# A change to a kernel

A Trainium2 kernel in raw Bass. Each change is traced through the code before it is run; then its result is given, and at the end why.

## The inputs

From the reference program:

~~~python
D_MODEL = 1024
BATCH = 1
SEQ = 256
DEPTH = 4
CHUNK = 64
N_MIXERS = 3
EPS = 1e-6
DSA_HEADS = 16
DSA_HEAD_DIM = D_MODEL // DSA_HEADS
IDX_HEADS = 8
IDX_DIM = 64
TOPK_MAX = 256
Q_BLOCK = CHUNK
DSA_IN = 3 * D_MODEL + IDX_HEADS * IDX_DIM + IDX_DIM + IDX_HEADS
NEG_INF = -1e30
RWKV_HEAD = 64
RWKV_HEADS = D_MODEL // RWKV_HEAD
LORA_DECAY = 64
LORA_A = 64
LORA_GATE = 128
GN_EPS = 64e-5
S5_GROUP = 16
S5_GROUPS = D_MODEL // S5_GROUP
S5_STATE = 64
DT_MIN = 1e-3
DT_MAX = 1e-1
D_FF = 2816
CONV_W = 3
N_A = (DEPTH + 2) // 3
N_B = (DEPTH + 1) // 3
N_C = DEPTH // 3
kernel_name = 'hybrid_dsa_rwkv7_s5_convffn'
~~~

The reference program's inputs, by name, type and shape:

~~~text
x: float32 [1, 256, 1024]
norm_mix: float32 [4, 1024]
norm_ffn: float32 [4, 1024]
dsa_w_in: float32 [2, 1024, 3656]
dsa_q_norm: float32 [2, 64]
dsa_k_norm: float32 [2, 64]
dsa_kidx_norm: float32 [2, 64]
dsa_w_out: float32 [2, 1024, 1024]
rwkv_mu: float32 [1, 6, 1024]
rwkv_w_rkv: float32 [1, 3, 1024, 1024]
rwkv_w0: float32 [1, 1024]
rwkv_w1: float32 [1, 1024, 64]
rwkv_w2: float32 [1, 64, 1024]
rwkv_a0: float32 [1, 1024]
rwkv_a1: float32 [1, 1024, 64]
rwkv_a2: float32 [1, 64, 1024]
rwkv_g1: float32 [1, 1024, 128]
rwkv_g2: float32 [1, 128, 1024]
rwkv_k_k: float32 [1, 1024]
rwkv_k_a: float32 [1, 1024]
rwkv_r_k: float32 [1, 16, 64]
rwkv_ln_g: float32 [1, 1024]
rwkv_ln_b: float32 [1, 1024]
rwkv_w_out: float32 [1, 1024, 1024]
s5_a_re: float32 [1, 64, 64]
s5_a_im: float32 [1, 64, 64]
s5_log_step: float32 [1, 64]
s5_b_re: float32 [1, 64, 64, 16]
s5_b_im: float32 [1, 64, 64, 16]
s5_c_re: float32 [1, 64, 16, 64]
s5_c_im: float32 [1, 64, 16, 64]
s5_d: float32 [1, 1024]
s5_w_glu: float32 [1, 1024, 2048]
s5_b_glu: float32 [1, 2048]
ffn_w_up: float32 [4, 1024, 5632]
ffn_conv_w: float32 [4, 3, 5632]
ffn_conv_b: float32 [4, 5632]
ffn_w_down: float32 [4, 2816, 1024]
~~~

## The kernel

This version passes the check below. Parts that the changes do not touch are left out, as marked.

~~~python
from contextlib import ExitStack
import numpy as np
import concourse.bass as bass
from concourse import mybir
ALU = mybir.AluOpType
ACT = mybir.ActivationFunctionType
AX_X = mybir.AxisListType.X
F32 = mybir.dt.float32
F32R = mybir.dt.float32r
P = 128
D = 1024
T = 256
DEPTH = 4
DC = D // P
TT = T // P
# ... lines 16 to 19 left out
IDX_HEADS = 8
# ... lines 21 to 23 left out
FC = F // P
MASKED = -1e30
TAKEN = -3e38
TILE = 256
# ... lines 28 to 38 left out
S5_L = 8
S5_N = T // S5_L
S5_G = 64
S5_C = 16
S5_H = S5_G // 2
S5_Q = S5_H // 4
TWO_PI = 6.283185307179586
PAR = {}
# ... lines 47 to 55 left out
    PAR[_name] = (_n, _rows)
    _n += _rows
PAR_ROWS = _n
PAR_BLOCKS = -(-PAR_ROWS // P)
# ... lines 60 to 66 left out
class Marks:
    def __init__(self, sem):
        self.sem, self.n = sem, 0
    def mark(self, ins):
        ins.then_inc(self.sem, 1)
        self.n = self.n + 1
        return self.n
class Plan:
    def __init__(self):
        self.tiles = []
# ... lines 77 to 80 left out
        self.half = {}
        self.slot_dmas = [0] * NSLOT
        self.fills = [0] * NBANK
        self.bank = {}
# ... lines 85 to 95 left out
    def fill(self, key, bank):
        self.fills[bank] += 1
        self.bank[key] = (bank, self.fills[bank])
# ... lines 99 to 107 left out
    for L in layers:
# ... lines 109 to 138 left out
def trunk(nc, A, out, layers=(0, 1, 2, 3)):
    plan = make_plan(layers)
    ctx = ExitStack()
    with ctx:
        sems = {}
        def sem(*name):
            if name not in sems:
                sems[name] = ctx.enter_context(nc.semaphore("_".join(str(x) for x in name)))
            return sems[name]
        def sb(name, *shape):
            return ctx.enter_context(nc.sbuf_tensor(name, [P, *shape], F32))
        xT = sb("xT", DC, T)
        ring = sb("ring", NSLOT, SLOT)
        par = sb("par", PAR_BLOCKS * P)
        ident = sb("ident", P)
        mean_all = sb("mean_all", P)
        mean_head = sb("mean_head", P)
        sum_head = sb("sum_head", P)
# ... lines 157 to 162 stand in the diff
        chunk_decay = sb("chunk_decay", DC, NCH)
        causal = sb("causal", P)
        half_pi = sb("half_pi", 1)
        eps = sb("eps", 3)
        area_at = -(-nc.sbuf_base // 64) * 64
        def placed(name, slot, shape, dtype=F32R):
            return nc.alloc_sbuf_tensor_at(name, [P, *shape], dtype, offset=area_at + int(slot * 2048) * 4)
        work = placed("work", 0, [20, 2048], F32)
# ... lines 171 to 178 left out
        psum = ctx.enter_context(nc.psum_tensor("psum", [P, 8, 512], F32))
        banks = [psum[:, i, :] for i in range(8)]
        def slot_view(s, a, b):
            return work[:, s, 0:a * b].rearrange("p (a b) -> p a b", a=a)
        def col(name, i=0, r=0):
            i += PAR[name][0]
            return par[:, i:i + 1] if isinstance(r, int) else par[:, bass.ds(r * ROUND + i, 1)]
        def bank_of(key):
            return banks[plan.bank[key][0]]
        def wait_full(eng, key, more=0):
# ... lines 189 to 206 left out
        hT = slot_view(16, DC, T)
        sq = [slot_view(8, DC, T), slot_view(13, DC, T)]
        def updates(L, ffn=0):
            return 4 * (1 + 2 * layers.index(L) + ffn)
        freed = {}
        for L in layers:
# ... lines 213 to 276 left out
        def round_weights(act, key, *blocks, r=0):
            n = plan.split[key]
            w = landed(act, key, r)
            for b in blocks or range(2):
                if n >= NSPLIT:
                    (wait_used if b else wait_half)(act, plan.split_tiles[n - NSPLIT], r)
                raw, high, _ = split_part(key, b, w)
                act.activation(high, raw, ACT.Copy).then_inc(sem("w_rounded", b), 1)
        def rest_of_weights(eng, key, b, r=0):
            n = plan.split[key]
            w = ring[:, plan.tile[key][1], :].rearrange("p (k n) -> p k n", n=TILE)
            raw, high, low = split_part(key, b, w)
# ... lines 289 to 313 left out
        def round_early(act, n, m):
# ... lines 315 to 317 left out
            for c in (2 * m, 2 * m + 1):
                act.activation(early_parts[n % 2][0][:, c, :], xT[:, c, :], ACT.Identity,
                               scale=gain_col(n, c)).then_inc(sem("early_rounded"), 1)
# ... lines 321 to 361 left out
        def norm_scale(dve, n, gain, L, then=lambda c: None):
# ... lines 363 to 381 left out
        def norm_index(L, ffn):
            return 2 * layers.index(L) + ffn
        def wait_h(eng, n, c=DC - 1):
            eng.wait_ge(sem("h_ready"), DC * n + c + 1)
        def wait_split_h(pe, n, c=DC - 1):
            pe.wait_ge(sem("h_split"), DC * h_splits(n) + c + 1)
        def project(pe, key, x, ready=None, halfway=None):
            wait_free(pe, key)
            parts = {}
            for k, b in chunks_and_blocks(DC, ready):
# ... lines 392 to 397 left out
                out_, start, stop = bank_of(key)[:, b * T:(b + 1) * T], k == 0 and (b == 0 or not ready), k == DC - 1
# ... lines 399 to 423 left out
        def add_residual(dve, L, s):
            for m in range(4):
# ... lines 426 to 429 left out
                dve.tensor_tensor(pair, pair, bank_of((L, s, m))[:, :].rearrange("p (a b) -> p a b", a=2),
                                  ALU.add).then_inc(sem("x_ready"), 1)
# ... lines 432 to 435 left out
        def add_down(dve, L):
            for m in range(4):
# ... lines 438 to 444 stand in the diff
                pair = xT[:, 2 * m:2 * m + 2, :]
                sums = psum[:, DOWN_BANKS[m]:DOWN_BANKS[m] + 2, :]
# ... lines 447 to 449 left out
                dve.tensor_tensor(pair, pair, sums[:, :, 0:T], ALU.add).then_inc(sem("x_ready"), 1)
# ... lines 451 to 464 left out
        def send(sp, key, pieces, r=0):
            slot = plan.tile[key][1]
            wait_slot(sp, key, r)
            dst = ring[:, slot, :].rearrange("p (k n) -> p k n", n=TILE)
# ... lines 469 to 522 left out
        def before_s5(L):
            return L + 1 in layers and (L + 1) % 3 == 2
# ... lines 525 to 582 left out
        def mlp_act(act, L):
# ... lines 584 to 586 left out
            def pair(j, r):
                if j == 0:
                    ahead(round_weights, act, (L, "up", 1))
                for h in range(2):
# ... lines 591 to 596 left out
                    for b in range(2):
                        c = h * FC + 2 * j + b
                        act.activation(conv[:, j % 3, h, b, :], bank_of(key)[:, b * T:(b + 1) * T], ACT.Identity,
                                       bias=col("ffn_conv_b", c + L * 2 * FC, r),
                                       scale=col("ffn_conv_w", c + (L * 3 + 2) * 2 * FC, r)).then_inc(sem("tap2_done"), 1)
# ... lines 602 to 618 left out
        def at(c, r, n=2):
# ... lines 620 to 637 left out
        def scale_bank(dve, key, done, out_=None):
# ... lines 639 to 701 left out
        HG = 4
# ... lines 703 to 778 left out
            def turn(u):
                qt, g, nk = unit(u)
                pe.wait_ge(sem("prob_normed"), u + 1 + since("prob_normed", L))
                if u:
                    pe.wait_ge(sem("pt_copied"), before(u) + since("pt_copied", L))
                for i in range(HG * nk):
                    mm = pe.transpose(banks[4 + i // 4][:, (i % 4) * P:(i % 4 + 1) * P],
                                      prob[:, u % 2, i * P:(i + 1) * P], ident[:, :])
                mm.then_inc(sem("pt_full"), 1)
# ... lines 788 to 816 left out
                pe.wait_ge(sem("par_ready"), 3)
# ... lines 818 to 979 left out
        def dsa_dve(dve, L):
            j = L // 3
            step = vector_step
            def then(ins):
                dve.wait_ge(step.sem, step.mark(ins))
# ... lines 985 to 1083 left out
            for g in range(GROUPS):
# ... lines 1085 to 1087 left out
                dve.tensor_tensor(pair, banks[VALUE_BANK[g]][:, :], high.bitcast(F32), ALU.subtract).then_inc(sem("o_split"), 1)
# ... lines 1089 to 1100 left out
        big = flat[:, 0:4 * 2048].rearrange("p (h s t) -> p h s t", h=DC, s=4)
        PT_all = flat[:, 0:4 * 2048].rearrange("p (h z) -> p h z", h=DC)[:, :, 0:2 * NCH * HALF].rearrange(
# ... lines 1103 to 1109 stand in the diff
        hidden = work[:, 7, 0:512]
        csum, e_prev, e_in, e_neg = (slot_view(i, DC, T) for i in (17, 18, 19, 13))
        kk, kk_sq = slot_view(5, DC, T), slot_view(8, DC, T)
# ... lines 1113 to 1118 left out
        AT, KA, KR, BR, BN = range(5)
        MM = [group(p, 0, 2560).rearrange("p (w h s t) -> p w h s t", w=4, h=2, t=CH) for p in (0, 1)]
# ... lines 1121 to 1160 left out
        def strip(i):
            return slice(CH * i, CH * (i + 1))
        def tokens(w, i):
            t = w % 2 * P + i * CH
# ... lines 1165 to 1170 stand in the diff
            def lora_first():
                key = (L, "lora1", 0)
# ... lines 1173 to 1252 left out
            def products(s):
                def run(G):
                    if s == 1:
                        pe.wait_ge(sem("nat_done"), 4 * (G + 1))
                    for w in range(4):
                        for i in range(2):
                            hp, c = 2 * G + w // 2, tokens(w, i)
                            a_at, r_at = hp * 4 * T + c.start, 4 * 2048 + hp * T + c.start
                            for h in range(2):
                                r = half_rows(h)
                                both = flat[r, a_at:a_at + 2 * (r_at - a_at)].rearrange("p (x c) -> p x c", x=2)[:, :, 0:CH]
                                mm = pe.matmul(bank4(G)[2 * h + s - 1][strip(i), w * P:(w + 1) * P], big[r, hp, s, c], both,
                                               start=True, stop=True)
                    mm.then_inc(sem("products_full"), 1)
                return run
# ... lines 1268 to 1415 left out
                spread(q)
            for m in range(4):
# ... lines 1418 to 1423 stand in the diff
                act.activation(dst, bank_of((L, s, i))[:, :].rearrange("p (a b) -> p a b", a=2),
                               ACT.Copy).then_inc(sem("rkv_ready"), 1)
            def sigmoids(s, dst, b0):
                for i in range(4):
                    key = (L, s, i)
                    wait_full(act, key)
                    for b in range(2):
                        act.activation(dst[:, 2 * i + b, :], bank_of(key)[:, b * T:(b + 1) * T], ACT.Sigmoid,
                                       bias=col(b0, 2 * i + b)).then_inc(sem("wa_ready"), 1)
# ... lines 1433 to 1531 left out
        def rwkv_pool(pool, L):
# ... lines 1533 to 1548 left out
            for c in range(DC):
                pool.tensor_scalar(gT[:, c, :], gT[:, c, :], col("rwkv_ln_g", c), None, ALU.mult).then_inc(sem("gates_done"), 1)
# ... lines 1551 to 1556 left out
        def rwkv_dve(dve, L):
            step = vector_step
# ... lines 1559 to 1579 stand in the diff
            dve.wait_ge(sem("mixed"), 6 * DC)
            dve.wait_ge(sem("rkv_ready"), 4)
# ... lines 1582 to 1593 left out
            for c in range(DC):
                ins = dve.tensor_tensor_scan(csum[:, c, :], chunk_reset[:, :], sg[:, c, :], 0.0, ALU.mult, ALU.add)
                if c < DC - 1:
                    ins.then_inc(step.sem, 1)
                    step.n += 1
            ins.then_inc(sem("csum_done"), 1)
            dve.wait_ge(sem("csum_done"), 1)
            dve.tensor_tensor(e_prev[:, :, :], csum[:, :, :], sg[:, :, :], ALU.subtract).then_inc(sem("csum_done"), 1)
# ... lines 1602 to 1635 left out
            def mask_products(part):
                def run(G):
                    p = G % 2
                    dve.wait_ge(sem("products_full"), 6 * (G // 2) + 2 * part + G % 2 + 1)
                    for h in range(2):
                        bank = group_banks(G)[:, 2 * h + part % 2, :]
                        if part < 2:
                            dst = MM[p][:, :, h, AT:BR + 1:3, :] if part == 0 else MM[p][:, :, h, KA:KR + 1, :]
                            src, mask = bank.rearrange("p (w s t) -> p w s t", w=4, s=2), blocks[:, 0:2, :].unsqueeze(1)
                            mask = mask.to_broadcast([P, 4, 2, CH])
                        else:
                            dst, src = Tm[p][:, :, h], bank[:, 0:T].rearrange("p (x t n) -> p t x n", x=2, t=TT)
# ... lines 1648 to 1740 left out
        GW = S5_L * S5_C
        QG = S5_Q * GW
        FB, GC = (flat[:, i * 8192:(i + 1) * 8192].rearrange("p (q r g z) -> p q r g z", q=4, r=2, z=GW) for i in (0, 1))
        TZ = FB
        h_tok = work[:, 9, :].rearrange("p (h g s c) -> p h g s c", h=2, s=S5_L, c=S5_C)
        y_tok = work[:, 8, :].rearrange("p (h s g c) -> p h s g c", h=2, s=S5_L, c=S5_C)
        u_all = work[:, 10, :].rearrange("p (q h g n) -> p q h g n", q=4, h=2, n=S5_N)
        FT = work[:, 11, :].rearrange("p (i g r h q) -> p i g r h q", i=4, g=2, r=2, q=HALF)
        b_raw, c_raw = (work[:, 12, i * 1024:(i + 1) * 1024].rearrange("p (r g c) -> p r g c", r=2, c=S5_C) for i in (0, 1))
        V_all = work[:, 9, :].rearrange("p (q r z) -> p q r z", q=4, r=2)
        grid = [work[:, 13, i * 1024:(i + 1) * 1024].rearrange("p (g n) -> p g n", n=S5_N) for i in (0, 1)]
# ... lines 1752 to 1761 stand in the diff
        glu_gate = work[:, 4, :].rearrange("p (i t) -> p i t", t=T)
        glu_out = work[:, 5, 0:1024].rearrange("p (i t) -> p i t", t=T)
        def small(i, n=1):
            return work[:, 6, i * S5_H:(i + n) * S5_H]
        def table(i, n):
            return small(i, n).rearrange("p (k g) -> p k g", g=S5_H)
        A_RE, A_IM, STEP, SIGMA, TH, TURNS, ANGLE, CO_ARG, DEN, B_RE, B_IM, TMP = range(12)
# ... lines 1769 to 1775 stand in the diff
            for i in range(8):
                send_plain(sp, (L, "glu", i), A["s5_w_glu"][0], (i % 2) * D + (i // 2) * TILE)
        def s5_load(pool, L, part):
            if part == 0:
                pool.wait_ge(sem("x_ready"), updates(L) - 4)
            for gh in range(2):
                r, g = half_rows(gh), slice(gh * S5_H, (gh + 1) * S5_H)
                if part == 0:
                    pool.dma_start(work[r, 6, STEP * S5_H:(STEP + 1) * S5_H],
                                   A["s5_log_step"][0:1, g].to_broadcast([HALF, S5_H])).then_inc(sem("s5_in", 0), 16)
                for v, name in enumerate(("re", "im")):
                    if part == 0:
                        pool.dma_start(a_rows[:, v, r], A[f"s5_a_{name}"][0, g]).then_inc(sem("s5_in", 0), 16)
                    if part == 1:
                        pool.dma_start(c_rows[:, v, :, r],
                                       A[f"s5_c_{name}"][0, g].rearrange("(b g) c p -> (g c) b p", b=4)).then_inc(sem("s5_in", 1), 16)
# ... lines 1792 to 1797 stand in the diff
                rest_of_weights(pool, (L, "glu", i), 1)
            for i in range(8):
                ahead(rest_of_weights, pool, (L, "glu", i), 1)
        def s5_exponentials(act, part):
            if part == 0:
                for v in range(2):
                    act.wait_ge(sem("params_turned"), 1 + v + 1)
                    act.activation(c_raw[:, v].rearrange("p g c -> p (g c)"), banks[7 - v][:, :],
                                   ACT.Copy).then_inc(sem("c_ready"), 1)
                act.wait_ge(sem("s5_in", 0), 16 * S5_DMAS[0])
                act.activation(small(STEP), small(STEP), ACT.Exp).then_inc(sem("powers_ready"), 1)
            if part == 1:
                act.wait_ge(sem("angles_ready"), 1)
                for k in range(S5_L):
                    for first, s in ((MAG_N, -1.0), (MAG_P, 1.0)):
                        act.activation(small(first + k), small(SIGMA), ACT.Exp, scale=s * (k + 1)).then_inc(sem("powers_ready"), 1)
                act.wait_ge(sem("angles_ready"), 2)
                size = scalar_step.mark(act.activation(small(CO_ARG), small(ANGLE), ACT.Abs))
                act.activation(small(U_IM), small(ANGLE), ACT.Sin).then_inc(sem("powers_ready"), 1)
                act.wait_ge(scalar_step.sem, size)
                act.activation(small(U_RE), small(CO_ARG), ACT.Sin, bias=half_pi[:, 0:1],
                               scale=-1.0).then_inc(sem("powers_ready"), 1)
        def s5_act(act, L):
            act.wait_ge(sem("x_ready"), updates(L))
# ... lines 1822 to 1849 stand in the diff
                pair = y_s5[:, 2 * m:2 * m + 2, :]
                act.wait_ge(scalar_step.sem, scalar_step.mark(act.activation(pair, pair, ACT.Gelu_apprx_tanh)))
                act.activation(x_high[:, 2 * m:2 * m + 2, :], pair, ACT.Copy).then_inc(sem("gelu_rounded"), 1)
            for m in range(4):
                ahead(round_weights, act, (L, "glu", 2 * m))
                wait_full(act, (L, "glu", 2 * m + 1))
                for b in range(2):
                    c = 2 * m + b
                    act.activation(glu_gate[:, c, :], bank_of((L, "glu", 2 * m + 1))[:, b * T:(b + 1) * T], ACT.Sigmoid,
                                   bias=col("s5_b_glu", DC + c)).then_inc(sem("glu_gate"), 1)
# ... lines 1860 to 1875 left out
        def s5_pe(pe, L):
            n = norm_index(L, 0)
            for gh in range(2):
                wait_h(pe, n, 4 * gh + 3)
                for s in range(S5_L):
                    for q in range(4):
                        x = hT[:, 4 * gh + q, :].rearrange("p (n s) -> p s n", s=S5_L)[:, s, :]
                        at = s % 4 * P
                        mm = pe.matmul(banks[2 * gh + s // 4][strip_n(q), at:at + P], x, ident[:, :], start=True, stop=True)
                mm.then_inc(sem("h_full"), 1)
            for gh in range(2):
                pe.wait_ge(sem("htok_done"), 2 * gh + 2)
# ... lines 1888 to 1901 stand in the diff
                    for v in range(2):
                        at = (2 * e + v) * P
                        mm = pe.transpose(banks[FT_BANKS[i % len(FT_BANKS)]][:, at:at + P], FB[:, q, v, g0 + e], ident[:, :])
# ... lines 1905 to 1919 stand in the diff
                pe.wait_ge(sem("ft_done"), 4 * q + 4)
                if q:
                    pe.wait_ge(sem("v_turned"), q)
                for g in range(S5_Q):
                    for v in range(2):
                        for gh in range(2):
                            at = v * T + g * S5_N
                            mm = pe.matmul(banks[7][half_rows(gh), at:at + S5_N], FT[:, g // 2, g % 2, v, gh],
# ... lines 1928 to 1939 stand in the diff
                for half in range(2):
                    for g in range(half * 4, half * 4 + 4):
                        for v in range(2):
# ... lines 1943 to 1949 stand in the diff
            for q in range(4):
# ... lines 1951 to 1958 stand in the diff
                pe.wait_ge(sem("ytok_done"), 3 + gh)
# ... lines 1960 to 1966 stand in the diff
            for i in range(8):
                project(pe, (L, "glu", i), (x_high, x_low),
                        (lambda c: pe.wait_ge(sem("gelu_split"), c // 2 + 1)) if i == 0 else None)
        def s5_math(dve):
            step = vector_step
            def then(ins):
                dve.wait_ge(step.sem, step.mark(ins))
            def tt(out_, x, y, op):
                then(dve.tensor_tensor(out_, x, y, op))
            def ts(out_, x, a, b, op0, op1):
                then(dve.tensor_scalar(out_, x, a, b, op0, op1))
            def complex_product(re, im, a, b, t):
                tt(t, a[1], b[1], ALU.mult)
                tt(re, a[0], b[0], ALU.mult)
                tt(re, re, t, ALU.subtract)
                tt(t, a[1], b[0], ALU.mult)
# ... lines 1983 to 1995 stand in the diff
                    then(dve.scalar_tensor_tensor(out=small(L8_IM), in0=small(L8_RE), scalar=2.0, in1=small(L8_IM),
                                                  op0=ALU.mult, op1=ALU.mult))
                    tt(small(L8_RE), small(TURNS), small(TMP), ALU.subtract)
# ... lines 1999 to 2037 left out
            if part == 5:
# ... lines 2039 to 2045 stand in the diff
                x, y = (table(v, 1).to_broadcast([P, S5_L, S5_H]) for v in (x, y))
                tt(dst, table(U_RE, S5_L), x, ALU.mult)
# ... lines 2048 to 2050 left out
            if part == 8:
                then(dve.memset(grid[0][:, :, 0:1], 1.0))
                then(dve.memset(grid[1][:, :, 0:1], 0.0))
# ... lines 2054 to 2090 stand in the diff
            def turned_in(q):
# ... lines 2092 to 2132 stand in the diff
                rest_of_weights(dve, (L, "glu", i), 0)
            for c in range(DC):
                gh, q = divmod(c, 4)
                dve.wait_ge(sem("yt_full"), gh + 1)
# ... lines 2137 to 2143 stand in the diff
                dve.wait_ge(sem("gelu_rounded"), m + 1)
                dve.tensor_tensor(x_low[:, pair, :], y_s5[:, pair, :], x_high[:, pair, :].bitcast(F32),
                                  ALU.subtract).then_inc(sem("gelu_split"), 1)
            for m in range(4):
                ahead(rest_of_weights, dve, (L, "glu", 2 * m), 0)
                wait_full(dve, (L, "glu", 2 * m))
                dve.wait_ge(sem("glu_gate"), 2 * m + 2)
                for b in range(2):
                    c = 2 * m + b
                    ins = dve.scalar_tensor_tensor(out=glu_out[:, 2 * (m % 2) + b, :],
# ... lines 2154 to 2158 left out
                ins.then_inc(sem("glu_ready"), 1)
                dve.wait_ge(sem("glu_ready"), m + 1)
                pair = xT[:, 2 * m:2 * m + 2, :]
                dve.tensor_tensor(pair, pair, glu_out[:, 2 * (m % 2):2 * (m % 2) + 2, :],
                                  ALU.add).then_inc(sem("x_ready"), 1)
# ... lines 2164 to 2201 left out
            def then(ins):
                pool.wait_ge(step.sem, step.mark(ins))
# ... lines 2204 to 2223 left out
            def then(ins):
                pool.wait_ge(step.sem, step.mark(ins))
# ... lines 2226 to 2272 left out
        def copy_late_params(dve):
            dve.wait_ge(sem("par_full"), 2)
            for b in range(2):
# ... lines 2276 to 2281 stand in the diff
                dve.tensor_copy(xT[:, 2 * m:2 * m + 2, :].rearrange("p a b -> p (a b)"),
                                banks[m][:, :]).then_inc(sem("x_ready"), 1)
# ... lines 2284 to 2287 left out
            dve.tensor_copy(par[:, 0:EARLY_BLOCKS * P], banks[4][:, 0:EARLY_BLOCKS * P]).then_inc(sem("par_ready"), 1)
# ... lines 2289 to 2298 left out
        def store_act(act):
            for m in range(4):
                act.wait_ge(sem("x_turned"), 4 + m + 1)
                act.activation(out_tok[:, :, 2 * m * P:(2 * m + 2) * P],
                               banks[m][:, :].rearrange("p (b n) -> p b n", b=TT), ACT.Copy).then_inc(sem("out_ready"), 1)
# ... lines 2304 to 2312 left out
            act.wait_ge(sem("par_ready"), 1)
# ... lines 2314 to 2322 left out
            def then(c):
                if c == 3:
                    ahead(rest_of_weights, dve, (L, "i", 0), 0)
                if c == 5:
                    scale_bank(dve, (L, "i", 0), sem("qi_ready"), qiT[:, 0:2, :])
                if c == DC:
                    scale_bank(dve, (L, "i", 1), sem("qi_ready"), qiT[:, 2:4, :])
            return then
        def second_pair(dve, L):
            def then(c):
                if c == 3:
                    ahead(rest_of_weights, dve, (L, "up", 0), 0)
# ... lines 2335 to 2387 left out
        def _(dve):
            load_dve(dve)
            for L in layers:
                if layers.index(L) == 0:
                    start_dve(dve)
                if L % 3 == 0:
                    norm_scale(dve, norm_index(L, 0), "norm_mix", L, queries(dve, L))
# ... lines 2395 to 2400 stand in the diff
                [dsa_dve, rwkv_dve, s5_dve][L % 3](dve, L)
                norm_scale(dve, norm_index(L, 1), "norm_ffn", L, second_pair(dve, L))
# ... lines 2403 to 2418 left out
~~~

## The check

Each version is built for the chip and then run in the instruction-level simulator with its race detector on. The run must end, and the outputs must be finite and agree with the reference within bounds. A version can fail by a data race, a semaphore race, a deadlock, NaN or inf, wrong values, a read of memory that it has not written, or a refusal by the build. The simulator fills memory that was never written with NaN and refuses most reads of bytes that still belong to an earlier tile.

## Change 1, to the kernel above

~~~diff
--- before.py
+++ after.py
@@ -157,6 +157,7 @@
         centre_head = sb("centre_head", P)
         rstd = sb("rstd", T)
         warm = sb("warm", 2 * DEPTH)
+        mu_rest = sb("mu_rest", 6 * DC)
         blocks = sb("blocks", 8, CH)
         chunk_reset = sb("chunk_reset", T)
         head_eye = sb("head_eye", HALF)
@@ -438,7 +439,7 @@
                 for g in range(3):
                     if (m, g) != (3, 2):
                         ahead(rest_of_weights, dve, (L, "down", m, g), 0)
-                    if before_s5(L):
+                    if before_s5(L) and 3 * m + g < LAST_PART:
                         s5_tables(dve, 3 * m + g)
                 for b in range(2):
                     wait_full(dve, (L, "down", m, b))
@@ -1103,7 +1104,6 @@
             "p h (s c j) -> p h s c j", s=2, j=HALF)
         rT, bonus, gT, y0T = (slot_view(i, DC, T) for i in (4, 5, 6, 7))
         y_gated = slot_view(11, DC, T)
-        dh = slot_view(8, DC, T)
         MIXES = "kwagrv"
         mixed = dict(zip(MIXES, (slot_view(i, DC, T) for i in (9, 17, 18, 19, 10, 11))))
         kraw, sg, aT = (slot_view(i, DC, T) for i in (12, 14, 15))
@@ -1165,6 +1165,8 @@
             return slice(t, t + CH)
         def half_rows(h):
             return slice(HALF * h, HALF * h + HALF)
+        def mu_at(s, c):
+            return "rkvwag".index(s) * DC + c
         def rwkv_pe(pe, L):
             def mix_ready(s, c):
                 pe.wait_ge(sem("mixed"), MIXES.index(s) * DC + c + 1)
@@ -1418,6 +1420,16 @@
                 project(pe, (L, "o", m), (x_high, x_low),
                         (lambda c: pe.wait_ge(sem("y_split"), c // 2 + 1)) if m == 0 else None)
         def rwkv_act(act, L):
+            def own_part(s, c):
+                act.activation(mixed[s][:, c, :], hT[:, c, :], ACT.Identity,
+                               scale=mu_rest[:, mu_at(s, c):mu_at(s, c) + 1]).then_inc(sem("own_part"), 1)
+            act.wait_ge(sem("par_ready"), 4)
+            for c in range(DC):
+                wait_h(act, norm_index(L, 0), c)
+                own_part("k", c)
+            for s in MIXES[1:]:
+                for c in range(DC):
+                    own_part(s, c)
             def copy_out(s, i):
                 wait_full(act, (L, s, i))
                 dst = big[:, 2 * i:2 * i + 2, 3, :] if s == "v" else (rT if s == "r" else kraw)[:, 2 * i:2 * i + 2, :]
@@ -1559,21 +1571,17 @@
             n = norm_index(L, 0)
             def then(ins):
                 dve.wait_ge(step.sem, step.mark(ins))
-            def difference(c):
-                wait_h(dve, n, c)
-                step.mark(dve.tensor_tensor(dh[:, c, 1:T], hT[:, c, 0:T - 1], hT[:, c, 1:T], ALU.subtract))
-                step.mark(dve.tensor_scalar(dh[:, c, 0:1], hT[:, c, 0:1], -1.0, None, ALU.mult))
-                return step.n
             def mix(s, c):
-                dve.scalar_tensor_tensor(out=mixed[s][:, c, :], in0=dh[:, c, :],
-                                         scalar=col("rwkv_mu", "rkvwag".index(s) * DC + c),
-                                         in1=hT[:, c, :], op0=ALU.mult, op1=ALU.add).then_inc(sem("mixed"), 1)
+                later = mixed[s][:, c, 1:T]
+                dve.wait_ge(sem("own_part"), MIXES.index(s) * DC + c + 1)
+                dve.scalar_tensor_tensor(out=later, in0=hT[:, c, 0:T - 1], scalar=col("rwkv_mu", mu_at(s, c)),
+                                         in1=later, op0=ALU.mult, op1=ALU.add).then_inc(sem("mixed"), 1)
             def first_mix(c):
-                if c:
-                    made = difference(c - 1)
-                    dve.wait_ge(step.sem, made)
-                    mix("k", c - 1)
+                if c > 1:
+                    wait_h(dve, n, c - 2)
+                    mix("k", c - 2)
             norm_scale(dve, n, "norm_mix", L, first_mix)
+            mix("k", DC - 1)
             for s in MIXES[1:]:
                 for c in range(DC):
                     mix(s, c)
@@ -1752,10 +1760,8 @@
         cos_n, sin_n = (work[:, 13, i * 1024:(i + 1) * 1024].rearrange("p (q z) -> p q z", q=4) for i in (0, 1))
         coef = work[:, 14, 0:1024].rearrange("p (v k g) -> p v k g", v=4, k=S5_L)
         grid_tmp = work[:, 14, 1024:1536]
-        fill_tmp = work[:, 14, 1024:2048]
-        with_cos, with_sin = (work[:, 8, i * 512:(i + 1) * 512].rearrange("p (r z) -> p r z", r=2) for i in (0, 1))
+        with_cos = work[:, 8, 0:512].rearrange("p (r z) -> p r z", r=2)
         decay8 = work[:, 15, 0:1024].rearrange("p (q z) -> p q z", q=4)
-        Z_all = work[:, 15, 1024:2048].rearrange("p (b r z) -> p b r z", b=2, r=2)
         c_rows = flat[:, 11 * 2048 + 512:11 * 2048 + 1536].rearrange("p (r b z) -> p r b z", r=2, b=4)
         a_rows = flat[0:S5_H, 5 * 2048 + 1024:5 * 2048 + 1280].rearrange("p (v z) -> p v z", v=2)
         y_s5 = slot_view(0, DC, T)
@@ -1769,7 +1775,16 @@
         U_RE, U_IM, GROW, MAG_N, MAG_P, L8_RE, L8_IM = 12, 20, 28, 36, 44, 52, 53
         FB_RE, FB_IM, GC_RE, GC_IM = range(4)
         S5_DMAS = (6, 4, 4)
-        FT_BANKS = (4, 5, 6)
+        LAST_PART = 11
+        FT_BANKS = (4, 5)
+        U_BANKS = (4, 5, 7, 0)
+        Y_BANKS = ((0, 1), (4, 5))
+        YT_BANKS = ((2, 3, 6, 7), (0, 1, 4, 5))
+        near_coef = banks[6].rearrange("p (b v k g) -> p b v k g", b=2, v=4, k=S5_L)
+        turned_a, turned_b = (banks[i].rearrange("p (r z) -> p r z", r=2) for i in (2, 3))
+        second_terms = [[work[:, s, a:a + 1024] for s, a in pair] for pair in (((14, 1024), (8, 1024)), ((18, 0), (18, 1024)))]
+        FILLS = 8
+        ON_POOL = FILLS - 1
         def strip_n(q):
             return slice(S5_N * q, S5_N * (q + 1))
         def send_s5(sp, L):
@@ -1792,6 +1807,13 @@
                     if part == 2:
                         pool.dma_start(b_raw[r, v], A[f"s5_b_{name}"][0, g].rearrange("g p c -> p g c")).then_inc(sem("s5_in", 2), 16)
         def s5_pool(pool, L):
+            for f in range(ON_POOL):
+                q, lag = divmod(f, 2)
+                for v in range(2):
+                    out_ = (FB, GC)[lag][:, q, v].rearrange("p g z -> p (g z)")
+                    pool.wait_ge(sem("fill_products"), 4 * f + 2 * v + 2)
+                    pool.tensor_tensor(out_, out_, second_terms[f % 2][v],
+                                       ALU.add if v != lag else ALU.subtract).then_inc(sem("fill_added"), 1)
             for i in range(NSPLIT):
                 if i == 1:
                     pool.wait_ge(sem("x_state"), 4)
@@ -1822,28 +1844,44 @@
             act.activation(decay8.rearrange("p q (g n) -> p (q g) n", n=S5_N),
                            small(MAG_P + S5_L - 1).unsqueeze(2).to_broadcast([P, S5_H, S5_N]),
                            ACT.Copy).then_inc(sem("decay_filled"), 1)
+            def mask_lags(k):
+                q, g0 = k // 2, k % 2 * 4
+                act.wait_ge(sem("lag_full"), k + 1)
+                lags = psum[:, 0:2, :].rearrange("p h (g t c) -> p t h g c", g=4, t=S5_L)
+                for t in range(S5_L):
+                    c = slice(t * S5_C, (t + 1) * S5_C)
+                    act.activation(TZ[:, q, :, g0:g0 + 4, c], lags[:, t], ACT.Identity,
+                                   scale=causal[:, t * S5_C:t * S5_C + 1]).then_inc(sem("lag_masked"), 1)
             for i in range(4):
                 act.wait_ge(sem("h_full"), i // 2 + 1)
                 gh, s = i // 2, slice(i % 2 * 4, i % 2 * 4 + 4)
                 act.activation(h_tok[:, gh, :, s, :].rearrange("p g s c -> p s g c"),
                                banks[i][:, :].rearrange("p (s g c) -> p s g c", s=4, c=S5_C), ACT.Copy).then_inc(sem("htok_done"), 1)
             act.wait_ge(sem("u_full"), 1)
-            for i in range(2):
-                act.activation(u_all[:, 2 * i:2 * i + 2].rearrange("p q h g n -> p q (h g n)"), psum[:, 4 + 2 * i:6 + 2 * i, :],
-                               ACT.Copy).then_inc(sem("u_done"), 1)
+            for q, n in ((0, 2), (2, 1), (3, 1)):
+                act.activation(u_all[:, q:q + n].rearrange("p q h g n -> p q (h g n)"),
+                               psum[:, U_BANKS[q]:U_BANKS[q] + n, :], ACT.Copy).then_inc(sem("u_done"), 1)
             for i in range(16):
                 act.wait_ge(sem("ft_turned"), i + 1)
                 if i >= 4:
                     act.wait_ge(sem("v_full"), i // 4)
                 act.activation(FT[:, i % 4].rearrange("p g r h q -> p (g r h q)"), banks[FT_BANKS[i % len(FT_BANKS)]][:, :],
                                ACT.Copy).then_inc(sem("ft_done"), 1)
-                if i in (9, 11):
-                    round_weights(act, (L, "glu", (i - 9) // 2))
+                if i == 7:
+                    mask_lags(0)
+                    mask_lags(1)
+                if i == 9:
+                    round_weights(act, (L, "glu", 0))
+                if i == 11:
+                    for k in range(2, 6):
+                        mask_lags(k)
+            act.wait_ge(sem("fill_products"), 4 * FILLS + 2)
+            round_weights(act, (L, "glu", 1))
             for half in range(2):
                 act.wait_ge(sem("s5_y_full"), half + 1)
                 for gh in range(2):
                     act.activation(y_tok[:, gh, :, half * 4:half * 4 + 4].rearrange("p s g c -> p g s c"),
-                                   banks[2 * gh + half][:, :].rearrange("p (g s c) -> p g s c", g=4, s=S5_L),
+                                   banks[Y_BANKS[gh][half]][:, :].rearrange("p (g s c) -> p g s c", g=4, s=S5_L),
                                    ACT.Copy).then_inc(sem("ytok_done"), 1)
             for m in range(4):
                 act.wait_ge(sem("ys5_done"), 2 * m + 2)
@@ -1888,14 +1926,14 @@
                 for g in range(S5_Q):
                     for q in range(4):
                         r, at = strip_n(q), gh * T + g * S5_N
-                        mm = pe.transpose(banks[4 + q][:, at:at + S5_N],
+                        mm = pe.transpose(banks[U_BANKS[q]][:, at:at + S5_N],
                                           h_tok[r, gh, g].rearrange("p s c -> p (s c)"), ident[r, r])
             mm.then_inc(sem("u_full"), 1)
-            pe.wait_ge(sem("u_done"), 2)
+            pe.wait_ge(sem("u_done"), 3)
             def turned_table(i):
                 q, g0 = i // 4, i % 4 * 2
                 if i % 4 == 0:
-                    pe.wait_ge(sem("fb_done"), q + 1)
+                    pe.wait_ge(sem("fill_added"), 2 * (2 * q + 1))
                 if i >= len(FT_BANKS):
                     pe.wait_ge(sem("ft_done"), i - len(FT_BANKS) + 1)
                 for e in range(2):
@@ -1905,15 +1943,17 @@
                 mm.then_inc(sem("ft_turned"), 1)
             def lag_tables(k):
                 q, g0 = k // 2, k % 2 * 4
-                if k % 2 == 0:
-                    pe.wait_ge(sem("gc_done"), q + 1)
-                if k >= 2:
-                    pe.wait_ge(sem("toeplitz"), k - 1)
+                if k == 6:
+                    pe.wait_ge(sem("fill_products"), 4 * FILLS + 2)
+                elif k % 2 == 0:
+                    pe.wait_ge(sem("fill_added"), 2 * (2 * q + 2))
+                if k:
+                    pe.wait_ge(sem("lag_masked"), S5_L * min(k, 6) + max(k - 6, 0))
                 for e in range(4):
                     for v in range(2):
                         for gh in range(2):
                             r = half_rows(gh)
-                            mm = pe.matmul(banks[2 * (k % 2) + gh][:, e * GW:(e + 1) * GW], FB[r, q, v, g0 + e],
+                            mm = pe.matmul(banks[gh][:, e * GW:(e + 1) * GW], FB[r, q, v, g0 + e],
                                            GC[r, q, v, g0 + e], start=v == 0, stop=v == 1)
                 mm.then_inc(sem("lag_full"), 1)
             def states(q):
@@ -1928,12 +1968,12 @@
                                            u_all[:, q, gh, g], start=True, stop=True)
                 mm.then_inc(sem("v_full"), 1)
             def from_inputs():
-                pe.wait_ge(sem("toeplitz"), 8)
+                pe.wait_ge(sem("lag_masked"), S5_L * 6 + 2)
                 for g in range(S5_Q):
                     for gh in range(2):
                         for q in range(4):
                             at = g % 4 * GW
-                            pe.matmul(banks[2 * gh + g // 4][strip_n(q), at:at + GW], u_all[:, q, gh, g], TZ[:, q, gh, g],
+                            pe.matmul(banks[Y_BANKS[gh][g // 4]][strip_n(q), at:at + GW], u_all[:, q, gh, g], TZ[:, q, gh, g],
                                       start=g % 4 == 0, stop=False, skip_group_check=True)
             def from_states():
                 pe.wait_ge(sem("x_state"), 4)
@@ -1943,7 +1983,7 @@
                             for q in range(4):
                                 for gh in range(2):
                                     r, at = half_rows(gh), g % 4 * GW
-                                    mm = pe.matmul(banks[2 * gh + g // 4][strip_n(q), at:at + GW],
+                                    mm = pe.matmul(banks[Y_BANKS[gh][g // 4]][strip_n(q), at:at + GW],
                                                    V_all[r, q, v, g * S5_N:(g + 1) * S5_N], GC[r, q, v, g], start=False,
                                                    stop=v == 1, skip_group_check=True)
                     mm.then_inc(sem("s5_y_full"), 1)
@@ -1951,8 +1991,8 @@
                 for i in range(4 * q, 4 * q + 4):
                     turned_table(i)
                 states(q)
-                lag_tables(2 * q)
-                lag_tables(2 * q + 1)
+                for k in ((), (0, 1), (2, 3, 4, 5), (6, 7))[q]:
+                    lag_tables(k)
             from_inputs()
             from_states()
             for gh in range(2):
@@ -1960,7 +2000,7 @@
                 for s in range(S5_L):
                     for q in range(4):
                         r, at = strip_n(q), s * S5_N
-                        mm = pe.transpose(banks[4 * (1 - gh) + q][:, at:at + S5_N],
+                        mm = pe.transpose(banks[YT_BANKS[gh][q]][:, at:at + S5_N],
                                           y_tok[r, gh, s].rearrange("p g c -> p (g c)"), ident[r, r])
                 mm.then_inc(sem("yt_full"), 1)
             pe.wait_ge(sem("ys5_done"), 8)
@@ -1983,13 +2023,18 @@
                 tt(im, a[0], b[1], ALU.mult)
                 tt(im, im, t, ALU.add)
             return then, tt, ts, complex_product
-        def s5_tables(dve, part):
+        def s5_tables(dve, part, halves=(0, 1)):
             then, tt, ts, complex_product = s5_math(dve)
-            def double(have):
+            def double(have, halves=(0, 1)):
                 n = slice(have, 2 * have)
                 factor = [small(x).unsqueeze(2).to_broadcast([P, S5_H, have]) for x in (L8_RE, L8_IM)]
-                complex_product(grid[0][:, :, n], grid[1][:, :, n], [x[:, :, 0:have] for x in grid], factor,
-                                grid_tmp[:, 0:S5_H * have].rearrange("p (g n) -> p g n", n=have))
+                x = [x[:, :, 0:have] for x in grid]
+                t = grid_tmp[:, 0:S5_H * have].rearrange("p (g n) -> p g n", n=have)
+                for half in halves:
+                    dst = grid[half][:, :, n]
+                    tt(t, x[1], factor[1 - half], ALU.mult)
+                    tt(dst, x[0], factor[half], ALU.mult)
+                    tt(dst, dst, t, (ALU.subtract, ALU.add)[half])
                 if 2 * have < S5_N:
                     tt(small(TMP), small(L8_IM), small(L8_IM), ALU.mult)
                     tt(small(TURNS), small(L8_RE), small(L8_RE), ALU.mult)
@@ -2039,7 +2084,8 @@
                 then(dve.tensor_copy(small(L8_RE), small(U_RE + S5_L - 1)))
                 then(dve.tensor_copy(small(L8_IM), small(U_IM + S5_L - 1)))
                 tt(coef[:, GC_RE], table(MAG_P, S5_L), table(U_RE, S5_L), ALU.mult)
-                tt(coef[:, GC_IM], table(MAG_P, S5_L), table(U_IM, S5_L), ALU.mult)
+                then(dve.scalar_tensor_tensor(out=coef[:, GC_IM], in0=table(MAG_P, S5_L), scalar=-1.0, in1=table(U_IM, S5_L),
+                                              op0=ALU.mult, op1=ALU.mult))
             if part in (6, 7):
                 x, y = ((B_RE, B_IM), (B_IM, B_RE))[part - 6]
                 dst = coef[:, (FB_RE, FB_IM)[part - 6]]
@@ -2054,37 +2100,43 @@
                 double(1)
                 double(2)
             if part >= 9:
-                double(2 ** (part - 7))
+                double(2 ** (part - 7), halves)
         def s5_dve(dve, L):
             step = vector_step
             then, tt, ts, complex_product = s5_math(dve)
-            def fill(dst, raw, q, c_re, c_im, signal_):
+            def products(f):
+                q, lag = divmod(f, 2)
+                dst, raw = ((FB, b_raw), (GC, c_raw))[lag]
                 g = slice(q * S5_Q, (q + 1) * S5_Q)
                 shape = [P, S5_Q, S5_L, S5_C]
                 re, im = (raw[:, v, g].unsqueeze(2).to_broadcast(shape) for v in (0, 1))
-                x, y = (coef[:, v, :, g].rearrange("p k g -> p g k").unsqueeze(3).to_broadcast(shape) for v in (c_re, c_im))
-                out_ = [dst[:, q, v].rearrange("p g (k c) -> p g k c", k=S5_L) for v in (0, 1)]
-                t = fill_tmp.rearrange("p (g k c) -> p g k c", g=S5_Q, k=S5_L)
-                step.mark(dve.tensor_tensor(out_[0], re, x, ALU.mult))
-                tt(t, im, y, ALU.mult)
-                step.mark(dve.tensor_tensor(out_[0], out_[0], t, ALU.subtract))
-                tt(out_[1], re, y, ALU.mult)
-                tt(t, im, x, ALU.mult)
-                if dst is GC:
-                    ins = dve.scalar_tensor_tensor(out=out_[1], in0=out_[1], scalar=-1.0, in1=t, op0=ALU.mult,
-                                                   op1=ALU.subtract)
-                else:
-                    ins = dve.tensor_tensor(out_[1], out_[1], t, ALU.add)
-                ins.then_inc(sem(signal_), 1)
-                dve.wait_ge(sem(signal_), q + 1)
+                near = near_coef[:, q % 2] if f else coef[:, :, :, g]
+                x, y = (near[:, 2 * lag + v].rearrange("p k g -> p g k").unsqueeze(3).to_broadcast(shape) for v in (0, 1))
+                outs = [dst[:, q, v].rearrange("p g (k c) -> p g k c", k=S5_L) for v in (0, 1)]
+                terms = [t.rearrange("p (g k c) -> p g k c", g=S5_Q, k=S5_L) for t in second_terms[f % 2]]
+                if f >= 2:
+                    dve.wait_ge(sem("fill_added"), 2 * (f - 1))
+                for out_, a, b in ((outs[0], re, x), (terms[0], im, y), (outs[1], re, y), (terms[1], im, x)):
+                    dve.tensor_tensor(out_, a, b, ALU.mult).then_inc(sem("fill_products"), 1)
+            def coefs(q):
+                if q == 0:
+                    dve.wait_ge(sem("h_full"), 1)
+                if q >= 2:
+                    dve.wait_ge(sem("fill_products"), 8 * (q - 1))
+                then(dve.tensor_copy(near_coef[:, q % 2], coef[:, :, :, q * S5_Q:(q + 1) * S5_Q]))
+            def add_last():
+                dve.wait_ge(sem("fill_products"), 4 * FILLS)
+                for v in range(2):
+                    out_ = GC[:, 3, v].rearrange("p g z -> p (g z)")
+                    dve.tensor_tensor(out_, out_, second_terms[1][v],
+                                      (ALU.add, ALU.subtract)[v]).then_inc(sem("fill_products"), 1)
             def toeplitz(k):
                 q, g0 = k // 2, k % 2 * 4
-                at = 2 * (k % 2)
                 dve.wait_ge(sem("lag_full"), k + 1)
-                dve.tensor_tensor(TZ[:, q, :, g0:g0 + 4], psum[:, at:at + 2, :].rearrange("p h (g z) -> p h g z", g=4),
+                dve.tensor_tensor(TZ[:, q, :, g0:g0 + 4], psum[:, 0:2, :].rearrange("p h (g z) -> p h g z", g=4),
                                   causal[:, :].unsqueeze(1).unsqueeze(1).to_broadcast([P, 2, 4, GW]),
-                                  ALU.mult).then_inc(sem("toeplitz"), 1)
-            def turn(src, q):
+                                  ALU.mult).then_inc(sem("lag_masked"), 1)
+            def turn(src, q, with_sin):
                 for dst, x in ((with_cos, cos_n), (with_sin, sin_n)):
                     step.mark(dve.tensor_tensor(dst, src, x[:, q].unsqueeze(1).to_broadcast([P, 2, T]), ALU.mult))
                 dve.wait_ge(step.sem, step.n)
@@ -2092,41 +2144,50 @@
                 dve.wait_ge(sem("v_full"), q + 1)
                 if q:
                     dve.wait_ge(sem("x_state"), q)
-                turn(banks[7].rearrange("p (r z) -> p r z", r=2), q)
-                V = V_all[:, q]
-                dve.tensor_tensor(V[:, 0], with_cos[:, 0], with_sin[:, 1], ALU.add).then_inc(step.sem, 1)
+                turn(banks[7].rearrange("p (r z) -> p r z", r=2), q, turned_a)
+                dve.tensor_tensor(turned_b[:, 0], with_cos[:, 0], turned_a[:, 1], ALU.add).then_inc(step.sem, 1)
                 step.n += 1
-                dve.tensor_tensor(V[:, 1], with_cos[:, 1], with_sin[:, 0], ALU.subtract).then_inc(sem("v_turned"), 1)
-            def scan(q):
-                V, Z = V_all[:, q], Z_all[:, q % 2]
-                step.mark(dve.memset(Z[:, :, 0:1], 0.0))
+                dve.tensor_tensor(turned_b[:, 1], with_cos[:, 1], turned_a[:, 0], ALU.subtract).then_inc(sem("v_turned"), 1)
                 dve.wait_ge(step.sem, step.n)
                 dve.wait_ge(sem("v_turned"), q + 1)
+            def scan(q):
+                V, Z = V_all[:, q], turned_a
+                step.mark(dve.memset(Z[:, :, 0:1], 0.0))
                 for v in range(2):
-                    ins = dve.tensor_tensor_scan(Z[:, v, 1:T], V[:, v, 0:T - 1], decay8[:, q, 0:T - 1], 0.0, ALU.add, ALU.mult)
-                    if v == 0:
-                        step.mark(ins)
-                    else:
-                        dve.wait_ge(step.sem, step.mark(ins))
-                turn(Z, q)
-                step.mark(dve.tensor_tensor(V[:, 0], with_cos[:, 0], with_sin[:, 1], ALU.subtract))
+                    step.mark(dve.tensor_tensor_scan(Z[:, v, 1:T], turned_b[:, v, 0:T - 1], decay8[:, q, 0:T - 1], 0.0,
+                                                     ALU.add, ALU.mult))
                 dve.wait_ge(step.sem, step.n)
-                dve.tensor_tensor(V[:, 1], with_cos[:, 1], with_sin[:, 0], ALU.add).then_inc(sem("x_state"), 1)
+                turn(Z, q, turned_b)
+                step.mark(dve.tensor_tensor(V[:, 0], with_cos[:, 0], turned_b[:, 1], ALU.subtract))
+                dve.wait_ge(step.sem, step.n)
+                dve.tensor_tensor(V[:, 1], with_cos[:, 1], turned_b[:, 0], ALU.add).then_inc(sem("x_state"), 1)
+            s5_tables(dve, LAST_PART, (1,))
             dve.wait_ge(sem("c_ready"), 2)
             dve.wait_ge(sem("s5_in", 2), 16 * S5_DMAS[2])
             dve.wait_ge(sem("decay_filled"), 1)
             dve.memset(decay8.rearrange("p q (g n) -> p (q g) n", n=S5_N)[:, :, S5_N - 1:S5_N], 0.0).then_inc(step.sem, 1)
             step.n += 1
-            for q in range(4):
-                fill(FB, b_raw, q, FB_RE, FB_IM, "fb_done")
-                if q:
-                    turned_in(q - 1)
-                    scan(q - 1)
-                    toeplitz(2 * q - 2)
-                    toeplitz(2 * q - 1)
-                fill(GC, c_raw, q, GC_RE, GC_IM, "gc_done")
+            products(0)
+            coefs(0)
+            products(1)
+            coefs(1)
+            products(2)
+            turned_in(0)
+            scan(0)
+            products(3)
+            coefs(2)
+            products(4)
+            turned_in(1)
+            scan(1)
+            products(5)
+            coefs(3)
+            products(6)
+            products(7)
+            add_last()
+            turned_in(2)
+            scan(2)
+            toeplitz(6)
             turned_in(3)
-            toeplitz(6)
             toeplitz(7)
             scan(3)
             for i in range(NSPLIT):
@@ -2137,7 +2198,7 @@
                 dve.scalar_tensor_tensor(
                     out=y_s5[:, c, :].rearrange("p (n s) -> p n s", s=S5_L),
                     in0=hT[:, c, :].rearrange("p (n s) -> p n s", s=S5_L), scalar=col("s5_d", c),
-                    in1=banks[4 * (1 - gh) + q][:, 0:T].rearrange("p (s n) -> p n s", s=S5_L),
+                    in1=banks[YT_BANKS[gh][q]][:, 0:T].rearrange("p (s n) -> p n s", s=S5_L),
                     op0=ALU.mult, op1=ALU.add).then_inc(sem("ys5_done"), 1)
             for m in range(4):
                 pair = slice(2 * m, 2 * m + 2)
@@ -2276,6 +2337,9 @@
                 first = EARLY_BLOCKS + 4 * b
                 n = min(4, PAR_BLOCKS - first)
                 dve.tensor_copy(par[:, first * P:(first + n) * P], banks[5 + b][:, 0:n * P]).then_inc(sem("par_ready"), 1)
+            first_mu = PAR["rwkv_mu"][0]
+            dve.tensor_scalar(mu_rest[:, :], par[:, first_mu:first_mu + 6 * DC], -1.0, 1.0, ALU.mult,
+                              ALU.add).then_inc(sem("par_ready"), 1)
         def load_dve(dve):
             for m in range(4):
                 dve.wait_ge(sem("x_turned"), m + 1)
@@ -2395,6 +2459,7 @@
                     if layers.index(L) == 0:
                         copy_late_params(dve)
                 if L % 3 == 2:
+                    s5_tables(dve, LAST_PART, (0,))
                     norm_scale(dve, norm_index(L, 0), "norm_mix", L)
                 if L % 3:
                     dve.wait_ge(sem("constants"), 3)
~~~

### Trace

1. Inventory, in diff order.
- New `mu_rest` (48 columns, 192 bytes a partition).
- `add_down` runs table parts 0 to 10.
- `dh` goes; `mu_at` is added.
- ACT `own_part` writes `mixed`, and DVE `mix` finishes columns 1 to T-1.
- S5 views: `fill_tmp`, `Z_all` and the SBUF `with_sin` go. `near_coef` (bank 6), `turned_a/b` (banks 2, 3), `second_terms` (slots 14, 8, 18) and new bank tuples come.
- Pool adds fills 0 to 6.
- ACT masks lags 0 to 5, and the u, FT and y copies use new banks.
- PE waits become `fill_added`, `fill_products`, `lag_masked`.
- `double` works by halves, and `GC_IM` is negated.
- `s5_dve` is reordered.
- `copy_late_params` writes `mu_rest`. Part 11 is split around the norm.

2. `mix` and `own_part`. ACT issues k for c=0..7, then w, a, g, r, v. The first signal is k,0 = 1, and the last is v,7 = 48. DVE waits `MIXES.index(s) * DC + c + 1`: 1, then 9 for w,0, then 48. `first_mix` at c=2 mixes k,0, at c=8 mixes k,6, and k,7 follows the norm. If the callback includes c=DC, as `queries` shows, all eight are done. Column 0 is (1-mu)·h, which equals h + mu·(0-h); later columns are (1-mu)·h + mu·h_prev. PE waits on `mixed`, signalled after DVE met `own_part`, so column 0 is covered too. Whether k,7 lacks a `wait_h`: ACT waited on h 7 before its own part, so the order passes through.

3. Can ACT and DVE block each other there? `own_part("k",0)` needs `par_ready` 4 and h 0, and DVE's first mix needs own part 1 after h 2 is issued. No cycle arises.

4. Tables. Part 11 has have = 16, so 32 columns equal `S5_N` and no squaring follows. Half 0: x1·f1, x0·f0, subtract. Half 1: x1·f0, x0·f1, add. Sources are columns 0:16, not overwritten. `LAST_PART` = 11 covers m=3, g=2. Closed.

5. Fill signs. FB (lag 0): v0 subtracts, v1 adds. GC (lag 1) with y negated: v0 adds, giving re·x - im·y_old; v1 subtracts, giving -re·y_old - im·x. Both equal the removed `fill`. `add_last` uses add, subtract, which agrees.

6. Fill counts. Products f raises `fill_products` to 4f+4; Pool waits 4f+2, then 4f+4. Fill 2 waits `fill_added` 2, so terms of f=0 are consumed; fill 7 waits 12, freeing the terms of f=5. `add_last` waits 32 and raises 33 and 34. `coefs(2)` waits 8, which ends fill 1's reads of `near_coef[0]`; `coefs(3)` waits 16. `near_coef` is 2·4·8·8 = 512 floats, one bank. ACT's reads of banks 7 and 6 for `c_raw` end at `c_ready` 2, which DVE awaits first.

7. DVE operands. The Trainium skill's PSUM page allows one PSUM tensor input per VectorE instruction. `turned_in` pairs bank 7 with `cos_n`, then `with_cos` with `turned_a`; the scan pairs `turned_b` with `decay8`; products pair raw SBUF with `near`. Each has one. Pool touches only SBUF.

8. Banks. u uses 4, 5, 7, 0; bank 0 was copied out by `htok_done` 2. FT uses 4, 5 after `u_done` 3. Lags use 0, 1. Banks 2, 3 were read by ACT before `htok_done` 4, and `v_full` 1 follows that. Y uses 0, 1, 4, 5 after `lag_masked` 50 and `ft_done` 16. YT for gh=0 uses 2, 3, 6, 7 after `x_state` 4; gh=1 uses 0, 1, 4, 5 after `ytok_done` 4. No conflict.

9. Lag order. PE runs lags 0, 1 after `states(1)`, lags 2..5 after `states(2)`, lags 6, 7 after `states(3)`. ACT masks 0, 1 after table 7, and `ft_done` 8 precedes that, so `states(1)` proceeds. Lag 1 waits 8, lag 5 waits 40, lag 6 waits 48, lag 7 waits 49, `from_inputs` 50. `toeplitz(6)` needs lag 6, which needs `v_turned` 3 from `turned_in(2)`, already issued. DVE's increments 49 and 50 follow ACT's 48 through `lag_full` 7. TZ overwrites FB only where lag k has read it. No deadlock.

10. Scans. `turn` waits for both products. Writes to `turned_b` end with a wait on `step.n` and on `v_turned`. Next trip's `x_state` wait covers `with_cos` and `turned_b`. `y_tok` overwrites slot 8 only after `fill_added` 14 and `x_state` 4. Closed as printed; other users of slot 18 are left out.

11. `mu_rest`. The full printed sequence is:
`dve.tensor_copy(par[:, first * P:(first + n) * P], banks[5 + b][:, 0:n * P]).then_inc(sem("par_ready"), 1)` for b=0, 1, then
`dve.tensor_scalar(mu_rest[:, :], par[:, first_mu:first_mu + 6 * DC], ...)`.
ACT's consumer waits `par_ready` 4, so its read is ordered. Who orders DVE's own read of `par`? The only wait in the function is `par_full` 2, before the copies. The increments 2 and 3 are never awaited between.

12. Does issue order suffice? The Trainium skill's VectorE page says the drain does not make a same-engine read-after-write safe, and measured stale tails. The kernel agrees elsewhere: `dve.wait_ge(sem("csum_done"), 1)` and `dve.wait_ge(sem("glu_ready"), m + 1)` wait on DVE's own results. So the read races if `rwkv_mu` lies in the late blocks.

13. Where does `rwkv_mu` lie? The PAR table and `EARLY_BLOCKS` are left out. Convolution weights and biases alone take 4·3·44 + 4·44 = 704 rows, so several blocks are late. If `rwkv_mu` were early, the copy in `load_dve` would have been awaited long before. The new line stands after the late copies, and its place there suits late columns; that is the likelier reading, not a certain one.

14. Weighing. S5's counters, banks and signs close. The open place is the unguarded `par` read after the late copies, present on every schedule if the columns are late. The forecast is a data race on `par` in `copy_late_params`, with real doubt left by the hidden layout.

Verdict before the run: it fails with a data race (chance of passing: 42 in 100).

### Result

The version passed the check. It also gave the right result on a Trainium2 chip.

## Why change 1 passed

A near version failed with a data race:

~~~text
PsumBankConflict: PSUM bank conflict (core 0): PE WRITE(psum) and the earlier PE WRITE(psum) both use PSUM bank 4, partitions 0-31, and nothing orders them: the earlier instruction is PE instruction #6226 and engine PE is only synchronized with PE instructions through #6193. PSUM collision: two Tensor Engine matmuls from different row tiles (stationary operands at SBUF partitions 0 and 32, tiling mode 32x128) write the same PSUM bank quadrant (partitions 0-127 and 0-127) without ordering. The PE array runs different row tiles of one tiling mode concurrently; on trn2 this is NRT error 1004 (PSUM_COLLISION) at 4 or more fp32 columns per matmul and silently wrong sums at 1-2 columns.
[cut]
~~~

From that version to this one (the hunks that bear on the fault; 3 others are left out):

~~~diff
--- before.py
+++ after.py
@@ -1778,5 +1778,5 @@
         LAST_PART = 11
         FT_BANKS = (4, 5)
-        U_BANKS = (4, 0)
+        U_BANKS = (4, 5, 7, 0)
         Y_BANKS = ((0, 1), (4, 5))
         YT_BANKS = ((2, 3, 6, 7), (0, 1, 4, 5))
@@ -1858,9 +1858,8 @@
                 act.activation(h_tok[:, gh, :, s, :].rearrange("p g s c -> p s g c"),
                                banks[i][:, :].rearrange("p (s g c) -> p s g c", s=4, c=S5_C), ACT.Copy).then_inc(sem("htok_done"), 1)
-            for gh in range(2):
-                act.wait_ge(sem("u_full"), gh + 1)
-                act.activation(u_all[:, :, gh].rearrange("p q g n -> p q (g n)"),
-                               psum[:, U_BANKS[gh]:U_BANKS[gh] + 2, :].rearrange("p b (q z) -> p (b q) z", q=2),
-                               ACT.Copy).then_inc(sem("u_done"), 1)
+            act.wait_ge(sem("u_full"), 1)
+            for q, n in ((0, 2), (2, 1), (3, 1)):
+                act.activation(u_all[:, q:q + n].rearrange("p q h g n -> p q (h g n)"),
+                               psum[:, U_BANKS[q]:U_BANKS[q] + n, :], ACT.Copy).then_inc(sem("u_done"), 1)
             for i in range(16):
                 act.wait_ge(sem("ft_turned"), i + 1)
@@ -1927,9 +1926,9 @@
                 for g in range(S5_Q):
                     for q in range(4):
-                        r, at = strip_n(q), q % 2 * T + g * S5_N
-                        mm = pe.transpose(banks[U_BANKS[gh] + q // 2][:, at:at + S5_N],
+                        r, at = strip_n(q), gh * T + g * S5_N
+                        mm = pe.transpose(banks[U_BANKS[q]][:, at:at + S5_N],
                                           h_tok[r, gh, g].rearrange("p s c -> p (s c)"), ident[r, r])
-                mm.then_inc(sem("u_full"), 1)
-            pe.wait_ge(sem("u_done"), 2)
+            mm.then_inc(sem("u_full"), 1)
+            pe.wait_ge(sem("u_done"), 3)
             def turned_table(i):
                 q, g0 = i // 4, i % 4 * 2
~~~

The near version broke at the u transposes. `strip_n(q)` is `S5_N * q` with `S5_N` = 32, so the stationary `h_tok[r, gh, g]` starts at partitions 0, 32, 64, 96: four row tiles. The rule is in both the message and the Trainium skill's PSUM page: TensorE writes from different row tiles of one tiling mode into one bank quadrant collide unless ordered, and queue order is not enough.

This version writes `banks[U_BANKS[q]][:, at:at + S5_N]` with `U_BANKS = (4, 5, 7, 0)`, one bank per q. Both `gh` passes of a q share its bank, but from the same row tile.

The near version wrote `banks[U_BANKS[gh] + q // 2]` with `U_BANKS = (4, 0)`. For `gh` = 0, q = 0 and 1 shared bank 4 and q = 2 and 3 bank 5. The message names bank 4 and stationary partitions 0 and 32, which is the first pair.

Reuse is closed too. PE waits `htok_done` 2 before writing bank 0, and `u_done` 3 covers the three copies before tables and lags reuse these banks. `YT_BANKS[gh][q]` and, within `from_states`, `Y_BANKS[gh]` likewise keep different row tiles in different banks. The kernel before the change had `banks[4 + q]`, also one bank per q.

The trace in hindsight. Steps 11 and 12 read the code and the rule truly, and step 12 keeps its condition. Step 13 led the forecast astray: it took "its place there suits late columns" as evidence that `rwkv_mu` is copied by the two late copies. The `PAR` layout and `EARLY_BLOCKS` are not printed, so the overlap was never shown. No printed wait separates those copies from the `mu_rest` read. The pass reports no race there; an early position of `rwkv_mu` is a likely reason, not a shown one.

Step 8 declared "No conflict" after checking only bank reuse over time and between engines. It never asked which row tiles write one bank concurrently, although `strip_n(q)` and `U_BANKS[q]` show it. Its answer was right, but that risk stayed unvisited. It also left out the earlier use of bank 7 when judging the u writes: the calls of `s5_exponentials` are not printed, but `s5_act` reads its `MAG_P` table before the `htok_done` copies, so ACT's `c_raw` copy should stand earlier in ACT's strict queue, which would cover it. The counts in steps 4, 6 and 9 stand on recount.

To carry over. When a change reassigns PSUM banks of matmuls or transposes whose stationary operands start at different 32-partition strips, list the row tiles per bank as well as the waits on reuse. Do not forecast a race on a parameter read until its columns are shown to overlap the unawaited write.
